# A change to a kernel

A Trainium2 kernel in raw Bass. Each change is traced through the code before it is run; then its result is given, and at the end why.

## The inputs

From the reference program:

~~~python
D_MODEL = 2048
BATCH = 1
SEQ = 512
DEPTH = 1
DEC_BATCH = 8
DEC_SEQ = 1
PAST_LEN = 256
PAGE_SIZE = 128
HEAD_DIM = 64
N_HEADS = 16
D_ATTN = N_HEADS * HEAD_DIM
D_CONV = D_MODEL - D_ATTN
CONV_W = 3
DIL_STEPS = 128
DILATIONS = (1, 4, 16)
WINDOWS = tuple(DIL_STEPS * d for d in DILATIONS)
W_MAX = max(WINDOWS)
N_BUCKETS = 32
MAX_EXACT = N_BUCKETS // 2
MAX_DIST = W_MAX
D_FF = ((8 * D_MODEL + 2) // 3 + 255) // 256 * 256
D_PLE = 256
EPS = 1e-6
SPLITS = [D_ATTN, 2 * D_ATTN, 3 * D_ATTN, 3 * D_ATTN + D_CONV, 3 * D_ATTN + 2 * D_CONV]
D_IN = 3 * D_ATTN + 3 * D_CONV
kernel_name = "hymba_dilated_swa_shortconv_step"
_drawn_inputs = setup_inputs
def setup_inputs(seed: int = 0) -> dict:
    key = jax.random.key(seed)
    ks = jax.random.split(key, 24)
    f32 = jnp.float32
    nrm = lambda k, shape, s=1.0: jax.random.normal(k, shape, f32) * s
    gain = lambda k, shape: 1.0 + 0.05 * jax.random.normal(k, shape, f32)
    L_buf = min(W_MAX, PAST_LEN)
    return {
        "x_prompt": nrm(ks[0], (BATCH, SEQ, D_MODEL)),
        "x_sample": nrm(ks[1], (DEC_BATCH, DEC_SEQ, D_MODEL)),
        "p_prompt": nrm(ks[2], (DEPTH, BATCH, SEQ, D_PLE)),
        "p_sample": nrm(ks[3], (DEPTH, DEC_BATCH, DEC_SEQ, D_PLE)),
        "cache_k": nrm(ks[4], (DEPTH, DEC_BATCH, L_buf, N_HEADS, HEAD_DIM)),
        "cache_v": nrm(ks[5], (DEPTH, DEC_BATCH, L_buf, N_HEADS, HEAD_DIM)),
        "state_conv": nrm(ks[6], (DEPTH, DEC_BATCH, CONV_W - 1, D_CONV)),
        "rel_bias": nrm(ks[7], (N_BUCKETS, N_HEADS), 0.5),
        "g_mix": gain(ks[8], (DEPTH, D_MODEL)),
        "w_in": nrm(ks[9], (DEPTH, D_MODEL, D_IN), D_MODEL ** -0.5),
        "q_norm": gain(ks[10], (DEPTH, HEAD_DIM)),
        "k_norm": gain(ks[11], (DEPTH, HEAD_DIM)),
        "conv_w": nrm(ks[12], (DEPTH, CONV_W, D_CONV), CONV_W ** -0.5),
        "g_attn_out": gain(ks[13], (DEPTH, D_ATTN)),
        "g_conv_out": gain(ks[14], (DEPTH, D_CONV)),
        "w_out": nrm(ks[15], (DEPTH, D_ATTN + D_CONV, D_MODEL), (D_ATTN + D_CONV) ** -0.5),
        "g_ffn": gain(ks[16], (DEPTH, D_MODEL)),
        "w_gate": nrm(ks[17], (DEPTH, D_MODEL, D_FF), D_MODEL ** -0.5),
        "w_up": nrm(ks[18], (DEPTH, D_MODEL, D_FF), D_MODEL ** -0.5),
        "w_down": nrm(ks[19], (DEPTH, D_FF, D_MODEL), D_FF ** -0.5),
        "g_ple": gain(ks[20], (DEPTH, D_MODEL)),
        "w_ple_gate": nrm(ks[21], (DEPTH, D_MODEL, D_MODEL), D_MODEL ** -0.5),
        "w_ple_proj": nrm(ks[22], (DEPTH, D_PLE, D_MODEL), D_PLE ** -0.5),
    }
def setup_inputs(seed=0):
    import zlib
    import numpy as np
    out = dict(_drawn_inputs(seed))
    spreads = {}
    factors = {'g_ple': 21.502}
    for name, (base, spread) in spreads.items():
        noise = np.random.default_rng([zlib.crc32(name.encode()), seed]).standard_normal(out[name].shape)
        drawn = base * np.exp(spread * noise) if base else spread * noise
        out[name] = __import__('jax').numpy.asarray(drawn.astype(out[name].dtype))
    for name, factor in factors.items():
        out[name] = (out[name] * factor).astype(out[name].dtype)
    return out
~~~

## The kernel

This version passes the check below. Parts that the changes do not touch are left out, as marked.

~~~python
from contextlib import ExitStack
import numpy as np
import concourse.bass as bass
from concourse import mybir
F32 = mybir.dt.float32
F32R = mybir.dt.float32r
ALU = mybir.AluOpType
ACT = mybir.ActivationFunctionType
X = mybir.AxisListType.X
P = 128
D_MODEL, SEQ, DEC, PAST = 2048, 512, 8, 256
HEADS, HD = 16, 64
D_ATTN = HEADS * HD
D_CONV = D_MODEL - D_ATTN
# ... lines 15 to 17 left out
EPS = 1e-6
MASKED = -1e30
T = SEQ + DEC
HALF = T // 2
KT = D_MODEL // P
KA = D_ATTN // P
KC = D_CONV // P
QB = SEQ // P
KU = 8
UNIT = KU * P
RAW, HILO = 2, 4
# ... lines 29 to 33 left out
DOWN = ((4,), (7, 7), (8, 7), (6, 5))
# ... lines 35 to 40 left out
KINDS = (V_, K_, Q_, H_, C_, B_)
PAIR_UNITS = 2 * len(KINDS)
# ... lines 43 to 45 left out
G_UNITS = 7 * PAIRS
U_D = U_G + G_UNITS
# ... lines 48 to 52 left out
T_CONV = KA * len(KINDS)
# ... lines 54 to 57 left out
ROWS = dict(mix=0, ffn=KT, ple=2 * KT, attn=3 * KT, conv=3 * KT + KA, taps=3 * KT + KA + KC)
ROWS["q"] = ROWS["taps"] + 3 * KC
ROWS["k"] = ROWS["q"] + 1
N_ROWS = ROWS["k"] + 1
SQ_X = 0
SQ_CONV = SQ_X + 2 * (KC + KA - 1)
# ... lines 64 to 66 left out
N_X, N_CONV, N_ATTN, N_FFN, N_PLE = range(1, 6)
# ... lines 68 to 89 left out
class Span:
    def __init__(self, first, per=0, turn=0):
        assert first % HILO == 0 and per % HILO == 0
        self.first, self.per, self.turn = first, per, turn
    def count(self, u):
        return self.turn * self.per + (self.first + u + 1)
    def landed(self, u):
        first = self.first - G_UNITS if self.first >= U_D else self.first
        return self.turn * (16 * self.per // RAW) + 16 * ((first + u) // RAW + 1)
def build(nc, x_prompt, x_sample, p_prompt, p_sample, cache_k, cache_v, state_conv, rel_bias, g_mix,
# ... lines 100 to 111 left out
    def sem(name):
        return ctx.enter_context(nc.semaphore(name))
# ... lines 114 to 116 left out
    whi = sb("whi", [P, HILO, UNIT], F32R)
    wlo = sb("wlo", [P, HILO, UNIT], F32R)
    cols = sb("cols", [P, N_ROWS])
    ident = sb("ident", [P, P])
    ones = sb("ones", [P, P])
    rstd = sb("rstd", [P, T])
    gsq = sb("gsq", [P, T])
# ... lines 124 to 126 left out
    state_t = sb("state_t", [P, KC, 2 * DEC])
    row = tmp[0:2 * DEC, 3, 0:ROW_W]
    conv, gate_t, sq, qk_rstd = (tmp[:, n, :] for n in range(4))
# ... lines 130 to 137 left out
    acc_conv, acc_attn = sums[:, 0, :], sums[:, 1, :]
# ... lines 139 to 151 left out
    u_t = sb("u_t", [P, 2 + T], scope=mix)
# ... lines 153 to 191 left out
    last = ExitStack()
# ... lines 193 to 208 left out
    after = ExitStack()
# ... lines 210 to 219 left out
    def mixed(t):
# ... lines 221 to 234 left out
    aux = ctx.enter_context(nc.psum_tensor("aux", [P, 4, 512], F32))
    BANK_S, BANK_D, BANK_T, BANK_O = range(4)
# ... lines 237 to 245 left out
    aux_sum = (aux.rearrange("p b f -> p (b f)")[:, 0:2 * (1024 - HALF)]
               .rearrange("p (h t) -> p h t", h=2)[:, :, 0:HALF])
# ... lines 248 to 250 left out
    s_unit = sem("unit_multiplied")
    s_read = sem("product_read")
    s_x = sem("operand_tile_split")
# ... lines 254 to 262 left out
    s_sq, s_ssq, s_root, s_inv = sem("squared"), sem("heads_summed"), sem("root_ready"), sem("inverse_ready")
    s_qk, s_cols = sem("qk_normed"), sem("sample_cols")
    s_qkhi, s_khi2, s_qk2 = sem("qk_hi"), sem("k_hi_doubled"), sem("qk_split")
    s_nat, s_natsb, s_vhi, s_v2 = sem("nat_transposed"), sem("nat_copied"), sem("v_hi"), sem("v_split")
    s_u, s_tap, s_conv = sem("u_ready"), sem("conv_tap"), sem("conv_ready")
    s_ident, s_sqs, s_zero, s_pad = (sem("identity_cleared"), sem("squares_step"), sem("squares_cleared"),
                                     sem("u_padded"))
    d_v, d_k, d_small = sem("v_stored"), sem("k_stored"), sem("small_stored")
    l_skew = sem("skew_landed")
    s_score, s_biased, s_nmax, s_exp = sem("scores"), sem("biased"), sem("row_max_negated"), sem("exponentials")
    s_rden, s_prob, s_pt, s_pthi, s_pt2, s_pv, s_o = (sem("row_sum_inverted"), sem("probabilities"),
                                                      sem("probs_transposed"), sem("probs_hi"), sem("probs_split"),
                                                      sem("values_weighted"), sem("attention_read"))
    l_kc, l_vc, l_row = sem("cached_k_landed"), sem("cached_v_landed"), sem("row_bias_landed")
    s_qb, s_mul, s_key, s_str, s_row, s_sexp, s_pc, s_spv, s_out = (
# ... lines 278 to 283 stand in the diff
    s_h = sem("h_tile_summed")
    s_hsq, s_hsum = sem("h_tile_squared"), sem("h_squares_added")
    s_sig, s_f, s_fhi = sem("sigmoid"), sem("hidden_step"), sem("hidden_hi")
    d_h = [sem(f"h_stored{g}") for g in range(4)]
    d_fhi, d_flo = sem("hidden_hi_stored"), [sem(f"hidden_lo_stored{i}") for i in range(2)]
    l_f = [sem(f"hidden_landed{c}") for c in range(CHUNKS)]
    l_11, l_21, l_12 = sem("block11_landed"), sem("block21_landed"), sem("block12_landed")
# ... lines 291 to 302 left out
    def _(sp):
        def load(at, u, w, k0, nk, col, width=P):
            if not (at.first + u < RAW):
                sp.wait_ge(s_wlo, at.count(u) - RAW)
                sp.sem_inc(s_freed, 1)
            sp.dma_start(wraw[:, u % RAW, 0:nk * width].rearrange("p (k m) -> p k m", k=nk),
                         w[k0 * P:(k0 + nk) * P, bass.ds(col, width)].rearrange("(k p) m -> p k m", p=P)
# ... lines 310 to 314 left out
        def pair(at, j, first=False):
# ... lines 316 to 325 left out
        pair(FIRST, 0, first=True)
# ... lines 327 to 341 left out
        def block_pair(i, first=False, last=False):
# ... lines 343 to 361 left out
        sp.wait_ge(s_out, 4 * KA)
        block_pair(0, first=True)
# ... lines 364 to 377 left out
        for m in range(2, KT):
            load(Span(U_D), m, w_down, 0, DOWN[0][0], m * P)
            if m == 4:
                sp.wait_ge(s_unit, U_D)
# ... lines 382 to 400 left out
            load(Span(U_PLE), i, w_ple_proj, 0, KP, i * PT * P, PT * P)
        with sp.Fori(0, KT // 2) as i:
            at = Span(U_GATE, 4, i)
            for b in range(2):
                load(at, 2 * b, w_ple_gate, 0, KU, i * (2 * P) + b * P)
                load(at, 2 * b + 1, w_ple_gate, KU, KU, i * (2 * P) + b * P)
# ... lines 407 to 421 stand in the diff
                    mm(acc[:, slot, h, 0:HALF], w_h, x[:, 0, h * HALF:(h + 1) * HALF], start=begin, stop=False)
                for h in range(2):
# ... lines 424 to 430 stand in the diff
            return done
        def products(out, hi, lo, rhi, rlo, begin, end):
            mm(out, hi, rhi, start=begin, stop=False)
            mm(out, hi, rlo, start=False, stop=False)
            return mm(out, lo, rhi, start=False, stop=end)
        def attention(a, g, final=False):
            if g in (3, 5, 7, 9):
# ... lines 438 to 444 left out
                for kb in (0, q0 + 1, *range(1, q0 + 1)):
                    skip = kb > q0
                    done = products(aux[:, BANK_O, (q0 + skip) * P:(q0 + 2) * P], vhi[:, kb, :], vlo[:, kb, :],
# ... lines 448 to 450 left out
            if 1 <= g <= 8:
                c = g - 1
                if c == 0:
                    pe.wait_ge(s_natsb, 5 * a + 5)
# ... lines 455 to 457 left out
                for kb in range(c % QB + 1):
                    done = nc.tensor.transpose(aux[:, BANK_T, kb * P:(kb + 1) * P],
                                               prob[:, c % 2, kb * P:(kb + 1) * P], ident[:, :])
                done.then_inc(s_pt, 1)
            if g <= 7:
                e, qb = g // QB, g % QB
                if g == 0:
                    pe.wait_ge(s_root, 2 * a + 2)
# ... lines 466 to 497 left out
            if g == 9:
                if not final:
                    pe.wait_ge(s_root, 2 * a + 3)
# ... lines 501 to 504 left out
        def heads(j, a, g):
            if g == 8:
# ... lines 507 to 509 left out
                else:
                    pe.wait_ge(s_nroot, N_X)
                pe.wait_ge(s_sq, 2 * j + 1)
                spread_sum(headsum, sq).then_inc(s_ssq, 1)
            if g == 9:
                pe.wait_ge(s_root, 2 * j + 1)
                pe.wait_ge(s_sq, 2 * j + 2)
                spread_sum(headsum, sq).then_inc(s_ssq, 1)
            if g == 10:
# ... lines 519 to 521 left out
                pe.wait_ge(s_read, 6 * j + 3)
# ... lines 523 to 526 left out
            if g == 11:
                if a is not None:
                    pe.wait_ge(s_out, 4 * a + 2)
                pe.wait_ge(s_natsb, 5 * j + 2)
                pe.wait_ge(s_qk, 2 * j + 1)
                pe.wait_ge(s_u, j + 1)
# ... lines 533 to 537 left out
        def pair(at, j, a):
            for g in range(PAIR_UNITS):
# ... lines 540 to 542 left out
                if g % 2 == 0 and (a is not None or n >= 2):
                    pe.wait_ge(s_read, 6 * j + (n - 1))
# ... lines 545 to 547 left out
                if a is None and g == 4:
                    pe.wait_ge(s_cp0, 5)
                    pe.wait_ge(s_xsq, QB + 1)
# ... lines 551 to 553 left out
                    nc.tensor.transpose(aux[:, BANK_D, 0:DEC], gsq[0:DEC, QB:QB + 1].broadcast_to([DEC, P]),
                                        ident[0:DEC, 0:DEC]).then_inc(s_nsum, 1)
# ... lines 556 to 558 left out
        def transpose_x(t):
# ... lines 560 to 563 left out
            for b in range(QB):
                done = nc.tensor.transpose(aux[:, t % 4, b * P:(b + 1) * P], x_nat[:, b, t * P:(t + 1) * P], ident[:, :])
# ... lines 566 to 568 left out
        def small_inputs():
# ... lines 570 to 572 left out
            for t in range(KC):
                nc.tensor.transpose(aux[:, BANK_O, t * 2 * DEC:(t + 1) * 2 * DEC],
                                    state_nat[:, t * P:(t + 1) * P], ident[0:2 * DEC, 0:2 * DEC])
            pe.wait_ge(l_rows, 16 * 9)
            nc.tensor.transpose(aux[:, BANK_T, 0:N_ROWS - KT], gain_rows[:, :],
                                ident[0:N_ROWS - KT, 0:N_ROWS - KT])
            pe.wait_ge(l_table, 32)
            for h in range(2):
                done = mm(aux[0:HEADS, BANK_S + h, 0:BIAS_W // 2], rel[:, :],
# ... lines 582 to 585 left out
        nc.tensor.transpose(acc[:, 1, 1, 0:KT], mix_rows[:, :], ident[0:KT, 0:KT]).then_inc(s_tr0, 1)
        pe.wait_ge(l_xs, 16)
        for t in range(KT):
            done = nc.tensor.transpose(acc[:, 1, 0, t * DEC:(t + 1) * DEC], xs_nat[:, t * P:(t + 1) * P],
                                       ident[0:DEC, 0:DEC])
        done.then_inc(s_tr0, 1)
        for t in range(KU):
            transpose_x(t)
        pair(FIRST, 0, None)
# ... lines 595 to 613 stand in the diff
        with pe.Fori(0, 4) as i:
            at = Span(U_ATTN, 4, i)
            for b in range(4):
                pe.wait_ge(s_read, i * 4 + (T_ATTN + b - 1))
                unit(at, b, mixed, range(KC, KT), b % 2, True, True, (s_x, KT + KC + 1) if b == 0 else None)
        def triples(w, u, pairs, ready=False):
            to = bank(BANK_OF[u])
            for p in pairs:
                if ready:
                    pe.wait_ge(s_xp, p + 1)
                hi, lo, n = x_parts(p)
                w_h = whi[:, w % HILO, p * P:(p + 1) * P]
                w_l = wlo[:, w % HILO, p * P:(p + 1) * P]
                mm(to, w_h, hi[:, n, X_OF[u], :], start=p == 0, stop=False)
                mm(to, w_h, lo[:, n, X_OF[u], :], start=False, stop=False)
                done = mm(to, w_l, hi[:, n, X_OF[u], :], start=False, stop=p == KP2 - 1)
            return done
        def gate_up(at, it, r, fresh=False):
            first = fresh and r == 0
            if first:
                for u in (0, 1, 3):
                    pe.wait_ge(s_wlo, at.count(u))
                    if u != 1:
                        pe.wait_ge(s_read, T_D - 1 + u // 3)
                    triples(u, u, range(EARLY), ready=True)
            for u in range(7):
                w = 7 * r + u
                pe.wait_ge(s_wlo, at.count(w))
                if not first:
# ... lines 643 to 656 left out
                done.then_inc(s_unit, 1)
                if first and u == 1:
                    pe.wait_ge(s_hsum, KT - 1)
                    spread_sum(ones, acc_h).then_inc(s_nsum, 1)
# ... lines 661 to 675 left out
        def down_units(c, part):
            n0 = sum(DOWN[c][:part])
            return lambda n: f_slot(c, n), range(n0, n0 + DOWN[c][part])
        pe.wait_ge(l_f[0], 16 * DOWN[0][0])
        for b in range(4):
# ... lines 681 to 684 left out
            else:
                pe.wait_ge(s_read, T_D + b - 1)
            unit(Span(U_D), b, *down_units(0, 0), b % 2, True, True)
        with pe.Fori(1, KT // 4) as i:
            for b in range(4):
                pe.wait_ge(s_read, i * 4 + (T_D + b - 1))
                unit(Span(U_D, 4, i), b, *down_units(0, 0), b % 2, True, True)
        for c in range(1, CHUNKS):
# ... lines 693 to 695 left out
            with pe.Fori(0, KT // 2) as i:
                at = Span(U_CHUNK[c], 4, i)
                for b in range(2):
                    pe.wait_ge(s_read, i * 2 + (T_D + c * KT + b - 1))
# ... lines 700 to 702 left out
        at = Span(U_PLE)
        for i in range(KT // PT):
            pe.wait_ge(s_wlo, at.count(i))
            for n in range(PT):
# ... lines 707 to 709 left out
                pe.wait_ge(s_read, T_PLE + m - 1)
# ... lines 711 to 717 left out
                done.then_inc(s_unit if n == PT - 1 else s_pm, 1)
        pe.wait_ge(s_x, 3 * KT)
        pe.wait_ge(s_sqs, SQ_PLE)
# ... lines 721 to 746 left out
    def _(act):
        on = nc.scalar.activation
        def split(at, u, width=UNIT):
            act.wait_ge(landed[u % RAW], at.landed(u))
            if not (at.first + u < HILO):
                act.wait_ge(s_unit, at.count(u) - HILO)
            on(whi[:, u % HILO, 0:width], wraw[:, u % RAW, 0:width], ACT.Copy).then_inc(s_whi, 1)
        def root_of(tile, width):
            return on(halves(tile[:, :]), aux_sum, ACT.Sqrt, bias=EPS, scale=1.0 / width)
        def attention(a, g):
            if 1 <= g <= 8:
                c = g - 1
                w = (c % QB + 1) * P
                act.wait_ge(s_pt, 8 * a + (c + 1))
                if c >= 2:
                    act.wait_ge(s_pv, 4 * a + c // 2)
                on(pthi[:, 0:c % QB + 1, c % 2, :], aux[:, BANK_T, 0:w].rearrange("p (k f) -> p k f", f=P), ACT.Copy
                   ).then_inc(s_pthi, 1)
            if g <= 7:
                w = (g % QB + 1) * P
                act.wait_ge(s_nmax, 8 * a + (g + 1))
                on(prob[:, g % 2, 0:w], prob[:, g % 2, 0:w], ACT.Exp, bias=stats[:, 0:1],
                   accum_out=stats[:, 1:2]).then_inc(s_exp, 1)
            if g == 5:
                act.wait_ge(s_row, 5 * a + 2)
                on(row[:, :], row[:, :], ACT.Exp, bias=row_stats[:, 0:1], accum_out=row_stats[:, 1:2]
                   ).then_inc(s_sexp, 1)
        def q_hi(j, fresh=False):
            act.wait_ge(s_qk, 2 * j + 2)
            if fresh:
                act.wait_ge(d_spill, 64)
            on(q_both[0][0:HD, :], q_t[0:HD, 0:SEQ], ACT.Copy)
            on(q_both[1][HD:P, :], q_t[HD:P, 0:SEQ], ACT.Copy).then_inc(s_qkhi, 1)
        def heads(j, a, g, last):
# ... lines 781 to 785 left out
            if g == 8:
# ... lines 787 to 789 left out
                root_of(qk_rstd, HD).then_inc(s_root, 1)
                act.wait_ge(s_read, 6 * j + 3)
# ... lines 792 to 803 left out
            if g == 9:
                act.wait_ge(s_ssq, 2 * j + 2)
                root_of(qk_rstd, HD).then_inc(s_root, 1)
            if g == 10:
# ... lines 808 to 812 left out
                on(v_nat[:, :, :], aux[:, BANK_T, :].rearrange("p (b f) -> p b f", b=QB), ACT.Copy).then_inc(s_natsb, 1)
                on(small_nat[0:DEC, 0, :], aux[0:DEC, BANK_O, 0:P], ACT.Copy).then_inc(s_natsb, 1)
# ... lines 815 to 818 left out
                act.wait_ge(s_natsb, 5 * j + 1)
                on(vhi[:, :, :], v_nat[:, :, :], ACT.Copy).then_inc(s_vhi, 1)
            if g == 11:
# ... lines 822 to 826 left out
                on(k_nat[:, :, :], aux[:, BANK_T, :].rearrange("p (b f) -> p b f", b=QB), ACT.Copy).then_inc(s_natsb, 1)
                on(small_nat[0:DEC, 1, :], aux[0:DEC, BANK_O, P:2 * P], ACT.Copy).then_inc(s_natsb, 1)
                on(small_nat[0:DEC + 2, 2, :], aux[0:DEC + 2, BANK_O, 2 * P:3 * P], ACT.Copy).then_inc(s_natsb, 1)
        def pair(at, j, a, last=False):
            for g in range(PAIR_UNITS):
                split(at, g + HILO)
                if a is None and g == 4:
                    act.wait_ge(s_nsum, N_X)
                    on(rstd[:, 0:SEQ], aux[:, BANK_S, :], ACT.Sqrt, bias=EPS, scale=1.0 / D_MODEL)
                    on(rstd[:, SEQ:T], aux[:, BANK_D, 0:DEC], ACT.Sqrt, bias=EPS, scale=1.0 / D_MODEL
                       ).then_inc(s_nroot, 1)
# ... lines 838 to 840 left out
                if last and g == 10:
                    act.wait_ge(s_unit, U_CONV - 1)
# ... lines 843 to 845 left out
        def conv_hi(c):
            operand_hi(c, hid[:, KA + c, :], ROWS["conv"] + c).then_inc(s_xhi, 1)
# ... lines 848 to 856 left out
        on(cols[:, 0:KT], acc[:, 1, 1, 0:KT], ACT.Copy).then_inc(s_cp0, 1)
        act.wait_ge(s_tr0, 2)
        on(hid[:, :, SEQ:T], acc[:, 1, 0, 0:KT * DEC].rearrange("p (t b) -> p t b", b=DEC), ACT.Copy).then_inc(s_cp0, 1)
        def x_hi(t):
            act.wait_ge(s_xt, t + 1)
            operand_hi(t, hid[:, t, :], ROWS["mix"] + t).then_inc(s_xhi, 1)
        for t in range(KT):
# ... lines 864 to 869 left out
            if t in START_SPLITS:
                split(FIRST, START_SPLITS.index(t))
        x_hi(KT - 1)
        def square_x(b):
            if b > 0:
                act.wait_ge(s_xsq, b)
            on(x_trash, x_nat[:, b, :], ACT.Square, accum_out=gsq[:, b:b + 1]).then_inc(s_xsq, 1)
# ... lines 877 to 879 left out
        on(cols[:, KT:N_ROWS], aux[:, BANK_T, 0:N_ROWS - KT], ACT.Copy).then_inc(s_cp0, 1)
        on(state_t[:, :, :], aux[:, BANK_O, 0:KC * 2 * DEC].rearrange("p (t b) -> p t b", t=KC), ACT.Copy
           ).then_inc(s_cp0, 1)
        on(bias_sb.rearrange("h (a w) -> h a w", a=2), aux[0:HEADS, BANK_S:BANK_D + 1, 0:BIAS_W // 2], ACT.Copy
           ).then_inc(s_cp0, 1)
        for b in range(2, QB):
            square_x(b)
        act.wait_ge(s_xsq, QB)
        on(x_trash[0:DEC, :], xs_nat[:, :], ACT.Square, accum_out=gsq[0:DEC, QB:QB + 1]).then_inc(s_xsq, 1)
        pair(FIRST, 0, None)
        with act.Fori(0, KA - 2) as a:
            pair(Span(PAIR_UNITS, PAIR_UNITS, a), a + 1, a)
        pair(Span((KA - 1) * PAIR_UNITS), KA - 1, KA - 2, last=True)
# ... lines 893 to 910 stand in the diff
            if i == 14:
                act.wait_ge(s_nsum, N_ATTN)
                root_of(rstd_attn, D_ATTN).then_inc(s_nroot, 1)
        def block_hi(at, it, r, v):
            w = 7 * r + v
            nn = it * 4 + r
# ... lines 917 to 928 left out
            act.wait_ge(s_unit, at.count(w) - HILO)
            on(whi[:, w % HILO, :], source, ACT.Copy).then_inc(s_whi, 1)
        def half_scaled(p):
# ... lines 932 to 934 left out
            g0 = ROWS["ffn"] + 2 * p
            on(b12[:, p % 2, :], hid[:, 2 * p, HALF:T], ACT.Copy, scale=cols[:, g0:g0 + 1]).then_inc(s_b12, 1)
        def parts_hi(p):
            hi, _, n = x_parts(p)
            g0 = ROWS["ffn"] + 2 * p
            on(hi[:, n, 0, :], hid[:, 2 * p, 0:HALF], ACT.Copy, scale=cols[:, g0:g0 + 1])
            on(hi[:, n, 1:3, :], halves(hid[:, 2 * p + 1, :]), ACT.Copy, scale=cols[:, g0 + 1:g0 + 2])
            act.wait_ge(s_parts, 4 * p + 4)
            on(hi[:, n, 3:6, :], parts[p % 2][:, 0:3, :], ACT.Copy)
            on(hi[:, n, 6, :], parts[p % 2][:, 3, :], ACT.Copy, scale=-1.0).then_inc(s_xphi, 1)
        for i in range(KT):
# ... lines 946 to 956 left out
            on(acc_h if i == 0 else gsq[:, :], hid[:, i, :], ACT.Square).then_inc(s_hsq, 1)
        act.wait_ge(s_unit, U_G)
# ... lines 959 to 962 left out
        def gate_up(at, it, r, fresh=False, last=False):
            i = it * 2 + r // 2
            gate_set = tmp[:, r // 2 * 2:r // 2 * 2 + 2, :]
            first = fresh and r == 0
            for u in range(7):
                w = 7 * r + u
                act.wait_ge(s_unit, at.count(w))
# ... lines 970 to 990 left out
                if first and u == 2:
                    act.wait_ge(s_nsum, N_FFN)
                    root_of(rstd, D_MODEL).then_inc(s_nroot, 1)
# ... lines 994 to 1013 left out
        def first_copy(i, b):
            m = i * 4 + b
            act.wait_ge(s_unit, m + (U_D + 1))
            on(halves(hid[:, m, :]), acc_of(b % 2), ACT.Copy).then_inc(s_read, 1)
# ... lines 1018 to 1025 left out
        for c in range(1, CHUNKS):
# ... lines 1027 to 1031 left out
            with act.Fori(0, KT // 2) as i:
# ... lines 1033 to 1035 left out
                for b in range(2):
                    split(at, HILO + 2 + b)
                    if c == CHUNKS - 1:
                        m = i * 2 + b
                        act.wait_ge(s_read, i * 2 + (T_PLE - KT + b + 1))
                        on(slots_b[:, bass.ds(m + 1, 1), 0, :].squeeze(1), hid[:, m, :], ACT.Copy,
                           scale=cols[:, bass.ds(m + ROWS["ple"], 1)]).then_inc(s_xhi, 1)
# ... lines 1043 to 1076 left out
    def _(dve):
        V = nc.vector
        def split(at, u, width=UNIT):
            dve.wait_ge(s_whi, at.count(u))
            V.tensor_tensor(wlo[:, u % HILO, 0:width], wraw[:, u % RAW, 0:width],
                            whi[:, u % HILO, 0:width].bitcast(F32), ALU.subtract).then_inc(s_wlo, 1)
# ... lines 1083 to 1087 left out
        def attention(a, g, final=False):
# ... lines 1089 to 1133 left out
            if g == 5:
                dve.wait_ge(l_row, 16 * a + 16)
                dve.wait_ge(s_str, 2 * a + 1)
                V.scalar_tensor_tensor(row[:, :], aux[0:2 * DEC, BANK_D, 0:ROW_W], HD ** -0.5, row_bias[:, :],
                                       ALU.mult, ALU.add).then_inc(s_row, 1)
                dve.wait_ge(s_row, 5 * a + 1)
                V.tensor_reduce(row_stats[:, 0:1], row[:, :], X, ALU.max, negate=True).then_inc(s_row, 1)
            if g == 6:
                dve.wait_ge(s_sexp, a + 1)
                V.reciprocal(row_stats[:, 2:3], row_stats[:, 1:2]).then_inc(s_row, 1)
                dve.wait_ge(s_row, 5 * a + 3)
                V.tensor_scalar(row[:, :], row[:, :], row_stats[:, 2:3], None, ALU.mult).then_inc(s_row, 1)
                dve.wait_ge(s_row, 5 * a + 4)
                V.tensor_scalar(new_diag[:, :], ident[0:2 * DEC, 0:2 * DEC], row[:, PAST:PAST + 1], None,
                                ALU.mult).then_inc(s_row, 1)
            if g == 7:
                dve.wait_ge(s_str, 2 * a + 2)
                V.tensor_copy(p_cols.rearrange("p t c -> p (t c)"), aux[:, BANK_D, 0:3 * 2 * DEC]).then_inc(s_pc, 1)
                dve.wait_ge(s_pc, a + 1)
                dve.wait_ge(l_vc, 16 * a + 16)
                for t in range(KCACHE):
                    V.tensor_tensor(cached(t), cached(t), p_cols[:, t, :].rearrange("p (b e) -> p b e", b=DEC)
                                    .unsqueeze(3).broadcast_to([P, DEC, 2, HD]), ALU.mult).then_inc(s_wv, 1)
                dve.wait_ge(s_wv, 3 * a + 2)
                V.tensor_tensor(cached(0), cached(0), cached(1), ALU.add).then_inc(s_wv, 1)
            if g == 8:
                V.tensor_tensor(out_s[:, :, :], qkv_s[:, 2, :].unsqueeze(2).broadcast_to([P, DEC, 2]),
                                p_cols[:, KCACHE, :].rearrange("p (b e) -> p b e", b=DEC), ALU.mult).then_inc(s_out, 1)
            if g == 10:
                dve.wait_ge(s_out, 4 * a + 1)
                dve.wait_ge(s_spv, a + 1)
                if not final:
                    dve.wait_ge(s_root, 2 * a + 4)
                V.tensor_tensor(out_s[:, :, :], out_s[:, :, :],
                                aux[:, BANK_D, 0:DEC].unsqueeze(2).broadcast_to([P, DEC, 2]), ALU.add).then_inc(s_out, 1)
                dve.wait_ge(s_out, 4 * a + 2)
                for e in range(2):
                    V.tensor_copy(hid[e * HD:(e + 1) * HD, a, SEQ:T], out_s[e * HD:(e + 1) * HD, :, e]).then_inc(s_out, 1)
# ... lines 1172 to 1177 left out
        def norm_q(j, a):
            norm_head(q_t, ROWS["q"], 2 * j + 1)
            V.tensor_copy(qkv_s[:, 0, :], q_t[:, SEQ:T]).then_inc(s_cols, 1)
            if a is not None:
                dve.wait_ge(s_out, 4 * a + 1)
            V.tensor_copy(qkv_s[:, 2, :], v_t[:, SEQ:T]).then_inc(s_cols, 1)
        def q_lo(j):
            dve.wait_ge(s_qkhi, 2 * j + 2)
            for e in range(2):
                rows, others = slice(e * HD, (e + 1) * HD), slice((1 - e) * HD, (2 - e) * HD)
                done = V.tensor_tensor(q_both[e][others, :], q_t[rows, 0:SEQ], q_both[e][rows, :].bitcast(F32),
                                       ALU.subtract)
            done.then_inc(s_qk2, 1)
        def v_lo(j):
            dve.wait_ge(s_vhi, j + 1)
            V.tensor_tensor(vlo[:, :, :], v_nat[:, :, :], vhi[:, :, :].bitcast(F32), ALU.subtract).then_inc(s_v2, 1)
        def heads(j, a, g, last):
            if a is None and g == 5:
                dve.wait_ge(d_bias, 16)
                dve.wait_ge(s_xsq, QB + 1)
                V.memset(u_t[:, 0:2], 0.0).then_inc(s_pad, 1)
                dve.wait_ge(s_nroot, N_X)
                V.reciprocal(rstd[:, :], rstd[:, :]).then_inc(s_ninv, 1)
                dve.wait_ge(s_ninv, N_X)
                dve.wait_ge(s_read, 2)
                for tile in (v_t, k_t):
                    V.tensor_tensor(tile[:, :], tile[:, :], rstd[:, :], ALU.mult).then_inc(s_vk, 1)
            if g == 1:
                dve.wait_ge(s_unit, 12 * j + 2)
                if a is None:
                    dve.wait_ge(s_xsq, 1)
                    V.tensor_copy(halves(v_t[:, :]), acc_of(0)).then_inc(s_read, 1)
                else:
                    scaled(v_t[:, :], 0, rstd).then_inc(s_read, 1)
            if g == 3:
                dve.wait_ge(s_unit, 12 * j + 4)
                if a is None:
                    V.tensor_copy(halves(k_t[:, :]), acc_of(1)).then_inc(s_read, 1)
                else:
                    dve.wait_ge(s_nat, 2 * j)
                    scaled(k_t[:, :], 1, rstd).then_inc(s_read, 1)
            if g == 5:
                dve.wait_ge(s_unit, 12 * j + 6)
                if a is not None:
                    dve.wait_ge(s_qkhi, 2 * j)
                scaled(q_t[:, :], 0, rstd).then_inc(s_read, 1)
            if g == 7:
                dve.wait_ge(s_unit, 12 * j + 8)
                if a is not None:
                    dve.wait_ge(s_conv, j)
                scaled(conv[:, :], 1, rstd).then_inc(s_read, 1)
            if g == 9:
                dve.wait_ge(s_unit, 12 * j + 10)
                scaled(gate_t[:, :], 0, rstd).then_inc(s_read, 1)
                dve.wait_ge(s_read, 6 * j + 5)
                V.tensor_tensor(u_t[:, 2:2 + T], conv[:, :], gate_t[:, :], ALU.mult).then_inc(s_u, 1)
                if not last:
                    norm_q(j, a)
            if g == 8:
                norm_head(k_t, ROWS["k"], 2 * j)
                V.tensor_copy(qkv_s[:, 1, :], k_t[:, SEQ:T]).then_inc(s_cols, 1)
                dve.wait_ge(s_qkhi, 2 * j + 1)
                for e in range(2):
                    rows, others = slice(e * HD, (e + 1) * HD), slice((1 - e) * HD, (2 - e) * HD)
                    for to in (rows, others):
# ... lines 1243 to 1273 stand in the diff
            dve.wait_ge(s_inv, n + 1)
            V.scalar_tensor_tensor(tile[:, :], tile[:, :], cols[:, gain:gain + 1], qk_rstd[:, :],
                                   ALU.mult, ALU.mult).then_inc(s_qk, 1)
# ... lines 1277 to 1289 stand in the diff
        V.memset(ones[:, :], 1.0).then_inc(s_const, 1)
        V.memset(rel[BUCKETS:BUCKETS + 1, :], 1.0).then_inc(s_const, 1)
        V.memset(acc_conv, 0.0).then_inc(s_const, 1)
        V.memset(acc_attn, 0.0).then_inc(s_const, 1)
        for e in range(2):
            for d in range(2):
                V.memset(headsum[e * HD:(e + 1) * HD, d * HD:(d + 1) * HD], float(e == d)).then_inc(s_const, 1)
                V.memset(half_mask[e * HD:(e + 1) * HD, d:d + 1], float(e == d)).then_inc(s_const, 1)
        for t in range(KT):
            if t == 0:
                dve.wait_ge(s_cp0, 2)
            dve.wait_ge(s_xhi, t + 1)
            operand_lo(t, hid[:, t, :], ROWS["mix"] + t).then_inc(s_x, 1)
            if t in START_SPLITS:
                split(FIRST, START_SPLITS.index(t))
        dve.wait_ge(s_const, CONSTANTS)
        pair(FIRST, 0, None)
        with dve.Fori(0, KA - 2) as a:
# ... lines 1308 to 1323 stand in the diff
            scaled(act_t[:, :], i % 2, rstd).then_inc(s_read, 1)
# ... lines 1325 to 1333 stand in the diff
            if i == KT - 1:
                dve.wait_ge(s_nroot, N_ATTN)
                V.reciprocal(rstd_attn[:, :], rstd_attn[:, :]).then_inc(s_ninv, 1)
        def block_sum(at, it, r, n):
            nn = it * 4 + r
            if n == 1:
# ... lines 1340 to 1356 left out
            V.tensor_tensor(out, a, b, ALU.add).then_inc(s_sum, 1)
        def block_lo(at, r, v):
# ... lines 1359 to 1361 left out
            V.tensor_tensor(wlo[:, w % HILO, :], source, whi[:, w % HILO, :].bitcast(F32), ALU.subtract
# ... lines 1363 to 1390 left out
        def parts_lo(p):
# ... lines 1392 to 1405 left out
            V.scalar_tensor_tensor(lo[:, n, 6, :], parts[p % 2][:, 3, :], -1.0, hi[:, n, 6, :].bitcast(F32),
                                   ALU.mult, ALU.subtract).then_inc(s_xp, 1)
        def square_added(m):
# ... lines 1409 to 1411 left out
            V.tensor_tensor(acc_h, acc_h, gsq[:, :], ALU.add).then_inc(s_hsum, 1)
        dve.wait_ge(s_ninv, N_ATTN)
        for m in range(KT):
            dve.wait_ge(s_unit, m + (U_ATTN + 1))
            dve.wait_ge(s_h, m + KT)
            scaled(act_t[:, :], m % 2, rstd_attn).then_inc(s_read, 1)
            dve.wait_ge(s_read, m + (T_ATTN + 1))
            V.tensor_tensor(hid[:, m, :], act_t[:, :], hid[:, m, :], ALU.add).then_inc(s_h, 1)
# ... lines 1420 to 1434 left out
        def hidden_last(i, gate_set):
            dve.wait_ge(s_sc, i * 2 + 2)
            dve.wait_ge(s_f, i * 3 + 1)
            V.tensor_tensor(gate_set, gate_set, up_t[:, :, :], ALU.mult).then_inc(s_f, 1)
# ... lines 1439 to 1441 left out
        def gate_up(at, it, r, fresh=False, last=False):
# ... lines 1443 to 1446 left out
            first = fresh and r == 0
# ... lines 1448 to 1504 left out
        for c in range(1, CHUNKS):
# ... lines 1506 to 1512 left out
            with dve.Fori(0, KT // 2) as i:
# ... lines 1514 to 1516 left out
                for b in range(2):
# ... lines 1518 to 1529 left out
                    if c == CHUNKS - 1:
                        slot = slots_b[:, bass.ds(m + 1, 1), :, :].squeeze(1)
# ... lines 1532 to 1569 left out
    def _(pool):
# ... lines 1571 to 1590 left out
        def attention(a, fresh=False):
            load_values(a)
            if fresh:
                store_skew(8, 10)
                store_skew(10, 12)
            pool.wait_ge(s_row, 5 * a + 1)
            apart()
            load_bias(a + 1)
            if fresh:
                store_skew(12, 14)
            pool.wait_ge(s_spv, a + 1)
            apart()
            load_keys(a + 1)
            if fresh:
                store_skew(14, 16)
            pool.wait_ge(s_biased, 8 * a + 8)
            apart()
            if fresh:
                pool.wait_ge(d_skew, 16 * KA)
            load_skew(a + 1)
            pool.wait_ge(s_o, 2 * a + 2)
            pool.wait_ge(s_out, 4 * a + 4)
            add_squares(acc_attn, hid[:, a, :], 4 * a + (SQ_X + 2))
# ... lines 1614 to 1635 left out
        def gains(name, count, source):
            first = ROWS[name] - KT
# ... lines 1638 to 1777 left out
~~~

## The check

Each version is built for the chip and then run in the instruction-level simulator with its race detector on. The run must end, and the outputs must be finite and agree with the reference within bounds. A version can fail by a data race, a semaphore race, a deadlock, NaN or inf, wrong values, a read of memory that it has not written, or a refusal by the build. The simulator fills memory that was never written with NaN and refuses most reads of bytes that still belong to an earlier tile.

## Change 1, to the kernel above

~~~diff
--- before.py
+++ after.py
@@ -278,6 +278,7 @@
         sem("q_spread"), sem("keys_times_q"), sem("key_scores"), sem("samples_transposed"),
         sem("row_step"), sem("row_exponentials"), sem("prob_columns"), sem("cached_values_weighted"),
         sem("sample_step"))
+    s_wide = sem("conv_rstd_spread")
     s_wv = sem("cached_values_times_prob")
     s_nsum, s_nroot, s_ninv = sem("norm_summed"), sem("norm_root"), sem("norm_rstd")
     l_res = [sem(f"residual_landed{i}") for i in range(2)]
@@ -407,15 +408,15 @@
     @block.tensor
     def _(pe):
         mm = nc.tensor.matmul
-        def unit(at, u, operand, tiles, slot, first, last, ready=None, between=None):
+        def unit(at, u, operand, tiles, slot, first, last, ready=None, between=None, n0=0, signal=True):
             pe.wait_ge(s_wlo, at.count(u))
             for n, kt in enumerate(tiles):
                 if between:
                     between(n)
                 if ready:
                     pe.wait_ge(ready[0], ready[1] + n)
-                w_h = whi[:, u % HILO, n * P:(n + 1) * P]
-                w_l = wlo[:, u % HILO, n * P:(n + 1) * P]
+                w_h = whi[:, u % HILO, (n0 + n) * P:(n0 + n + 1) * P]
+                w_l = wlo[:, u % HILO, (n0 + n) * P:(n0 + n + 1) * P]
                 x = operand(kt)
                 begin, end = first and n == 0, last and n == len(tiles) - 1
                 for h in range(2):
@@ -424,7 +425,8 @@
                     mm(acc[:, slot, h, 0:HALF], w_h, x[:, 1, h * HALF:(h + 1) * HALF], start=False, stop=False)
                 for h in range(2):
                     done = mm(acc[:, slot, h, 0:HALF], w_l, x[:, 0, h * HALF:(h + 1) * HALF], start=False, stop=end)
-            done.then_inc(s_unit, 1)
+            if signal:
+                done.then_inc(s_unit, 1)
         def spread_sum(lhs, tile):
             for h in range(2):
                 done = mm(aux_sum[:, h, :], lhs[:, :], tile[:, h * HALF:(h + 1) * HALF], start=True, stop=True)
@@ -595,19 +597,28 @@
         with pe.Fori(0, KA - 1) as a:
             pair(Span(PAIR_UNITS, PAIR_UNITS, a), a + 1, a)
         at = Span(U_CONV)
-        for i in range(KT):
+        for i in range(2):
             pe.wait_ge(s_read, T_CONV + i - 1)
-            unit(at, i, mixed, range(KC), i % 2, True, True, (s_x, KT + 1) if i == 0 else None)
-            if i == 0:
-                pe.wait_ge(s_sqs, SQ_CONV)
-                pe.wait_ge(s_root, 2 * KA)
-                pe.wait_ge(s_natsb, 5 * KA)
-                mm(aux[:, BANK_D, 0:HALF], ones[:, :], acc_conv[:, 0:HALF], start=True, stop=True)
-                mm(aux[:, BANK_O, 0:HALF], ones[:, :], acc_conv[:, HALF:T], start=True, stop=True).then_inc(s_nsum, 1)
-            if i == 1:
-                pe.wait_ge(s_nroot, N_CONV)
-            if 1 <= i <= PAIR_UNITS:
-                attention(KA - 1, i - 1, final=True)
+            unit(at, i, mixed, range(KC - 1), i, True, False, (s_x, KT + 1) if i == 0 else None, signal=False)
+        unit(at, 0, mixed, (KC - 1,), 0, False, True, (s_x, KT + KC), n0=KC - 1)
+        pe.wait_ge(s_sqs, SQ_CONV)
+        pe.wait_ge(s_root, 2 * KA)
+        pe.wait_ge(s_out, 4 * KA - 2)
+        for b in range(QB):
+            mm(aux[:, BANK_D, b:b + 1], acc_conv[:, b * P:(b + 1) * P], ones[:, 0:1], start=True, stop=True)
+        mm(aux[0:DEC, BANK_D, QB:QB + 1], acc_conv[:, SEQ:T], ones[:, 0:1], start=True, stop=True).then_inc(s_nsum, 1)
+        unit(at, 1, mixed, (KC - 1,), 1, False, True, n0=KC - 1)
+        pe.wait_ge(s_ninv, N_CONV)
+        pe.wait_ge(s_natsb, 5 * KA)
+        for b in range(QB):
+            nc.tensor.transpose(aux[:, BANK_O, b * P:(b + 1) * P], gsq[:, b:b + 1].broadcast_to([P, P]), ident[:, :])
+        nc.tensor.transpose(aux[:, BANK_D, 0:DEC], gsq[0:DEC, QB:QB + 1].broadcast_to([DEC, P]),
+                            ident[0:DEC, 0:DEC]).then_inc(s_wide, 1)
+        for i in range(2, KT):
+            pe.wait_ge(s_read, T_CONV + i - 1)
+            unit(at, i, mixed, range(KC), i % 2, True, True)
+            if 2 <= i <= PAIR_UNITS + 1:
+                attention(KA - 1, i - 2, final=True)
             if i == 14:
                 pe.wait_ge(s_sqs, SQ_ATTN)
                 spread_sum(ones, acc_attn).then_inc(s_nsum, 1)
@@ -893,18 +904,19 @@
         at = Span(U_CONV)
         act.wait_ge(s_conv, KC)
         conv_hi(KC - 1)
-        q_hi(KA - 1)
         for i in range(KT):
             split(at, i + HILO)
             if i == 0:
                 act.wait_ge(s_nsum, N_CONV)
-                on(rstd[:, 0:HALF], aux[:, BANK_D, 0:HALF], ACT.Sqrt, bias=EPS, scale=1.0 / D_CONV)
-                on(rstd[:, HALF:T], aux[:, BANK_O, 0:HALF], ACT.Sqrt, bias=EPS, scale=1.0 / D_CONV).then_inc(s_nroot, 1)
-            if 1 <= i <= PAIR_UNITS:
-                attention(KA - 1, i - 1)
+                on(gsq[:, 0:QB], aux[:, BANK_D, 0:QB], ACT.Sqrt, bias=EPS, scale=1.0 / D_CONV)
+                on(gsq[0:DEC, QB:QB + 1], aux[0:DEC, BANK_D, QB:QB + 1], ACT.Sqrt, bias=EPS, scale=1.0 / D_CONV
+                   ).then_inc(s_nroot, 1)
+                q_hi(KA - 1)
+            if 2 <= i <= PAIR_UNITS + 1:
+                attention(KA - 1, i - 2)
             if i < KA - 1:
                 operand_hi(KC + i, hid[:, i, :], ROWS["attn"] + i).then_inc(s_xhi, 1)
-            if i == 11:
+            if i == 12:
                 act.wait_ge(s_o, 2 * KA)
                 act.wait_ge(s_out, 4 * KA)
                 operand_hi(KT - 1, hid[:, KA - 1, :], ROWS["attn"] + KA - 1).then_inc(s_xhi, 1)
@@ -1243,31 +1255,35 @@
                         done = V.tensor_tensor(k_lo2[to, e, :], k_t[rows, 0:SEQ], k_hi2[rows, e, :].bitcast(F32),
                                                ALU.subtract)
                 done.then_inc(s_qk2, 1)
-            if g == 10:
-                def tap(t):
-                    return cols[:, bass.ds(j + (ROWS["taps"] + t * KC), 1)]
-                old = state_t[:, j, :].rearrange("p (b t) -> p b t", t=2)
-                if a is None:
-                    dve.wait_ge(s_pad, 1)
-                dve.wait_ge(s_u, j + 1)
-                V.tensor_scalar(conv[:, :], u_t[:, 2:2 + T], tap(2), None, ALU.mult).then_inc(s_tap, 1)
-                for n, t in enumerate((1, 0)):
-                    dve.wait_ge(s_tap, 5 * j + (2 * n + 1))
-                    V.scalar_tensor_tensor(conv[:, 0:SEQ], u_t[:, t:t + SEQ], tap(t), conv[:, 0:SEQ],
-                                           ALU.mult, ALU.add).then_inc(s_tap, 1)
-                    V.scalar_tensor_tensor(conv[:, SEQ:T], old[:, :, t], tap(t), conv[:, SEQ:T],
-                                           ALU.mult, ALU.add).then_inc(s_tap, 1)
+            if g == 10 and not last:
+                conv_taps(j, a)
                 v_lo(j)
-                if not last:
-                    q_lo(j)
+                q_lo(j)
             if g == 11:
                 dve.wait_ge(s_unit, 12 * j + 12)
                 scaled(gate_t[:, :], 1, rstd).then_inc(s_read, 1)
+                if last:
+                    v_lo(j)
+                    conv_taps(j, a)
                 dve.wait_ge(s_read, 6 * j + 6)
                 dve.wait_ge(s_tap, 5 * j + 5)
                 if a is None:
                     dve.wait_ge(d_spill, 64)
                 V.tensor_tensor(hid[:, j + KA, :], conv[:, :], gate_t[:, :], ALU.mult).then_inc(s_conv, 1)
+        def conv_taps(j, a):
+            def tap(t):
+                return cols[:, bass.ds(j + (ROWS["taps"] + t * KC), 1)]
+            old = state_t[:, j, :].rearrange("p (b t) -> p b t", t=2)
+            if a is None:
+                dve.wait_ge(s_pad, 1)
+            dve.wait_ge(s_u, j + 1)
+            V.tensor_scalar(conv[:, :], u_t[:, 2:2 + T], tap(2), None, ALU.mult).then_inc(s_tap, 1)
+            for n, t in enumerate((1, 0)):
+                dve.wait_ge(s_tap, 5 * j + (2 * n + 1))
+                V.scalar_tensor_tensor(conv[:, 0:SEQ], u_t[:, t:t + SEQ], tap(t), conv[:, 0:SEQ],
+                                       ALU.mult, ALU.add).then_inc(s_tap, 1)
+                V.scalar_tensor_tensor(conv[:, SEQ:T], old[:, :, t], tap(t), conv[:, SEQ:T],
+                                       ALU.mult, ALU.add).then_inc(s_tap, 1)
         def norm_head(tile, gain, n):
             dve.wait_ge(s_root, n + 1)
             V.reciprocal(qk_rstd[:, :], qk_rstd[:, :]).then_inc(s_inv, 1)
@@ -1277,13 +1293,18 @@
             dve.wait_ge(s_qk, n + 1)
         def pair(at, j, a, last=False):
             for g in range(PAIR_UNITS):
-                split(at, g + HILO)
+                if not (last and g == PAIR_UNITS - 1):
+                    split(at, g + HILO)
                 if a is not None:
                     attention(a, g)
                 heads(j, a, g, last)
                 if last and g == 10:
                     for c in range(KC - 1):
                         conv_lo(c)
+            if last:
+                conv_lo(KC - 1)
+                split(at, PAIR_UNITS - 1 + HILO)
+                norm_q(KA - 1, KA - 2)
         def conv_lo(c):
             dve.wait_ge(s_xhi, KT + c + 1)
             operand_lo(c, hid[:, KA + c, :], ROWS["conv"] + c).then_inc(s_x, 1)
@@ -1308,16 +1329,17 @@
             pair(Span(PAIR_UNITS, PAIR_UNITS, a), a + 1, a)
         pair(Span((KA - 1) * PAIR_UNITS), KA - 1, KA - 2, last=True)
         at = Span(U_CONV)
-        conv_lo(KC - 1)
-        norm_q(KA - 1, KA - 2)
-        q_lo(KA - 1)
         for i in range(KT):
             m = (KA + i) % KT
             split(at, i + HILO)
             if i == 0:
                 dve.wait_ge(s_nroot, N_CONV)
-                V.reciprocal(rstd[:, :], rstd[:, :]).then_inc(s_ninv, 1)
-                dve.wait_ge(s_ninv, N_CONV)
+                V.reciprocal(gsq[:, 0:QB], gsq[:, 0:QB])
+                V.reciprocal(gsq[0:DEC, QB:QB + 1], gsq[0:DEC, QB:QB + 1]).then_inc(s_ninv, 1)
+                dve.wait_ge(s_wide, 1)
+                V.tensor_copy(rstd[:, 0:SEQ], aux[:, BANK_O, :])
+                V.tensor_copy(rstd[:, SEQ:T], aux[:, BANK_D, 0:DEC]).then_inc(s_wide, 1)
+                dve.wait_ge(s_wide, 2)
             dve.wait_ge(s_unit, U_CONV + i + 1)
             if i > 0:
                 dve.wait_ge(s_h, i)
@@ -1325,9 +1347,11 @@
             dve.wait_ge(s_read, T_CONV + i + 1)
             dve.wait_ge(l_res[i % 2], 16 * (i // 2 + 1))
             V.tensor_tensor(hid[:, m, :], act_t[:, :], res[:, i % 2, :], ALU.add).then_inc(s_h, 1)
-            if 1 <= i <= PAIR_UNITS:
-                attention(KA - 1, i - 1, final=True)
-            if i < KA - 1 or i == 11:
+            if i == 1:
+                q_lo(KA - 1)
+            if 2 <= i <= PAIR_UNITS + 1:
+                attention(KA - 1, i - 2, final=True)
+            if i < KA - 1 or i == 12:
                 t = min(i, KA - 1)
                 dve.wait_ge(s_xhi, KT + KC + t + 1)
                 operand_lo(KC + t, hid[:, t, :], ROWS["attn"] + t).then_inc(s_x, 1)
~~~

### Trace

1. Hunks in order.
 - New semaphore `s_wide`.
 - `unit` gains `n0` (weight column offset) and `signal`.
 - PE conv phase: units 0 and 1 run seven of KC=8 tiles, then the eighth. The squares of `acc_conv` go to BANK_D columns 0..4. Transposes of `gsq` go to BANK_O and BANK_D. Attention moves to i=2..13.
 - ACT: root into `gsq`, `q_hi` moved to i=0, attention moved, `i == 11` becomes 12.
 - DVE: `conv_taps` factored out, `v_lo`, `conv_lo`, `norm_q` and the last `split` reordered. Reciprocal on `gsq`, copies to `rstd`, `q_lo` moved to i=1, attention moved.

2. Matmul legality and shape. `mm(aux[:, BANK_D, b:b+1], acc_conv[:, b*P:(b+1)*P], ones[:, 0:1])` gives out[t,0] = sum over p of acc_conv[p,t], one column per token block, 128 rows. The decode block gives 8 rows at column 4. All are start=True on disjoint columns of one bank. Each start clears bits, not data, so no finished column is lost. HALF=260, and aux is F32 at 512 per bank, so every column fits.

3. Accumulation in units 0 and 1. `acc[:, slot, h, 0:HALF]` takes `first=True, last=False` for tiles 0..6, then `first=False, last=True` for tile 7. With `n0=KC-1` the weights are columns 896..1024 of slot `u % HILO`, correct for tile 7. Slots 0 and 1 lie in different acc banks, so unit 1's start does not clear unit 0's bits. The matmuls between them write aux only.

4. Unit signalling. The partial calls use `signal=False`; the closing calls increment `s_unit` for 0 and then 1. ACT's `split(at, i + HILO)` waits `s_unit >= at.count(u) - HILO`, that is U_CONV+i+1. At i=0 it needs unit 0 complete. DVE waits `U_CONV + i + 1`, as before.

5. Ready counts. `(s_x, KT + 1)` with seven tiles waits KT+1..KT+7; unit 0's tail waits KT+KC. Unit 1's first seven follow unit 0's in the PE queue, and its tail follows the KT+KC wait. DVE issues conv_lo 0..6 at g==10 and conv_lo(7) after g==11, in s_x order. Do later units lose a wait? They issue after those waits.

6. Can DVE supply conv_lo(7) without a cycle? DVE in the last pair does: g=11 attention, heads, conv_lo(7), which waits `s_xhi >= KT+8`. ACT's `conv_hi(KC - 1)` waits `s_conv >= KC`, incremented in DVE g==11 heads. ACT reaches this after its pair loop, whose g=11 split is `split(at, 11+HILO)`, needing unit 11 of the pair. ACT does not wait on the DVE split there. `if last and g == 10: act.wait_ge(s_unit, U_CONV - 1)` precedes the earlier conv_hi; that is unit index 10 of the pair, which PE reaches.

7. The DVE split for slot g+HILO=15 (conv unit 3) moves after heads 11. Does anything in heads g=11 need it? `dve.wait_ge(s_unit, 12 * j + 12)` needs pair unit 11, whose split was issued at g=7. PE needs conv units 0..3 at s_wlo: 0..2 from g=8..10, 3 only by i=3. No cycle. `s_wlo` order stays the same, and ACT reuses raw after `landed`, gated by SP on s_wlo.

8. `v_lo` in the last pair: s_vhi comes from ACT g==10, which needs PE g=10 transposes; PE reaches these with DVE's `norm_q` not involved (`s_read`, `6*j+3`). Moving v_lo and taps after `scaled(gate_t, 1)` raises a hazard: taps read u_t and write `conv`, and do not read `gate_t`; u_t was formed at g=9 from conv and the old gate. `scaled` writes gate_t after that product in the DVE queue, and DVE's own wait on `s_out` at `4*a+2` in attention g==10 stands between the two. `conv_taps` waits `s_u >= j+1`, and the product waits `s_tap >= 5*j+5`. The taps total five increments. The wait on `s_tap 5j+1` after the first scale and `5j+3` after the second pair are unchanged.

9. Does anybody wait for v_lo or taps earlier? PE g=11 waits `s_out, 4*a+2`, `s_natsb, 5*j+2`, `s_qk, 2*j+1` and `s_u, j+1`; none needs taps. Attention(KA-2) ran in the pair with its own v split. Does vlo still get read by it? PE attention(a, g) values are issued by g=9, and the old v_lo at g=10 already came before this later place.

10. `norm_q(KA-1, KA-2)` now sits before the conv phase but after conv_lo(7) and split. It waits `s_root >= 2*KA` through norm_head(n = 2j+1). In g==9 ACT issues `root_of(qk_rstd...)` after `s_ssq 2j+2`; unchanged. It also waits `s_out >= 4*a+1` with a=KA-2, given by DVE attention g=8 in the pair. Order on DVE was conv_lo(7), norm_q before too, with the split now between them.

11. PE wait `s_out >= 4*KA - 2` = 30. For a=KA-2=6, attention increments s_out at g=8 (25), g=10 (26, then 27 and 28). So after all of a=6, s_out is 28. 30 = 4*7+2 requires a=7's first two increments. Those come in DVE attention(7, 8) and (7, 10), which run at i=10 and i=12 of the conv loop. Must 4*KA be checked? KA = D_ATTN // P = 1024/128 = 8, so 4*KA-2 = 30, and a runs 0..7, with `sp.wait_ge(s_out, 4 * KA)` = 32 the total.

12. Does the counting hold? Each a contributes: g==8 one, g==10 one, then two tensor_copies, total 4, agreeing with `s_out, 4*a+4` on pool and 4*KA=32 overall. PE's `attention` and `heads` use `4 * a + 2` for BANK_D read. For a=KA-2 the same condition is 4*(KA-2)+2 = 4*KA-6 = 26. The new wait is 4 larger. Could left-out lines add increments? DVE attention g 0..4 is unprinted, but `dve.wait_ge(s_out, 4 * a + 1)` right after the g==8 increment fixes the count at one by then per round, and `4a+2` after the next.

13. Is 30 reachable before PE passes? DVE after its pair loop enters i=0: `split(at, 4)`, then `dve.wait_ge(s_nroot, N_CONV)`. s_nroot N_CONV comes from ACT at i=0, which waits `s_nsum >= N_CONV`, which comes from PE's matmuls after the `s_out` wait. DVE therefore cannot reach attention(7, 8). PE waits for s_out=30, ACT for s_nsum, DVE for s_nroot: a cycle, unless a=7's first two increments are earlier.

14. Is attention(KA-1) anywhere earlier? Pairs: FIRST has a=None; `Fori(0, KA-2)` calls pair(.., a+1, a) with a=0..5; the last uses a=KA-2=6. So a=7 runs only in the conv loop. PE itself runs attention(7) after this wait too. The question is then whether s_out's count is really 28. Is the sample step perhaps shifted? Pool's attention waits `s_out >= 4*a+4` in round a, PE's heads waits `4*a+2` in g==11 with the same a, and the printed g==10 block waits `4a+1` then `4a+2` then loops e in range(2) with `.then_inc(s_out, 1)` on each. Total for a=6 is 28.

15. Remaining places. DVE reciprocals on `gsq` columns touch [128,4] and [8,1], both written by ACT; the Trainium skill's same-queue caution is met by waits. The first reciprocal carries no increment, but the second's follows in a strict FIFO. `s_wide` 1 is PE's, 2 DVE's, ordered. ACT `q_hi` at i=0 follows `s_qk 2j+2` from norm_q, which precedes DVE's wait, so it closes.

16. Forecast: the wait `pe.wait_ge(s_out, 4 * KA - 2)` asks for increments of attention(7) that can only come after this same wait has passed. It stands on every schedule, ahead of any data question. Riskiest to the reading is an unseen s_out increment in the omitted DVE lines, but the exact waits `4a+1` and `4a+4` leave it no room. A deadlock is the outcome.

Verdict before the run: it deadlocks (chance of passing: 4 in 100).

### Result

The version deadlocked.

~~~text
DeadlockException: Deadlock detected!
simulate(): machine quiescent with 46 timeline(s) still parked — deadlock:
  core 0 I-11260: parked on SemWait { wait: SyncWait { sync_type: semaphore, id: 187, ant_name: Some("h_tile_summed"), wait_mode: sem_ge_imm, wait_value: Some(1), wait_reg: None }, receive_overhead_ns: 8 }
  core 0 I-247: parked on SemWait { wait: SyncWait { sync_type: semaphore, id: 103, ant_name: Some("weights_split"), wait_mode: sem_ge_reg, wait_value: None, wait_reg: Some("SP_tmp_244") }, receive_overhead_ns: 0 }
  core 0 I-2595: parked on SemWait { wait: SyncWait { sync_type: semaphore, id: 179, ant_name: Some("sample_step"), wait_mode: sem_ge_imm, wait_value: Some(30), wait_reg: None }, receive_overhead_ns: 29 }
  core 0 I-7269: parked on SemWait { wait: SyncWait { sync_type: semaphore, id: 182, ant_name: Some("norm_summed"), wait_mode: sem_ge_imm, wait_value: Some(2), wait_reg: None }, receive_overhead_ns: 8 }
[cut]
~~~

## Trying a fix

Steps 11 and 13 found it: `sample_step` parked at 30 is `s_out` at `4 * KA - 2`; `norm_summed` parked at 2 is `N_CONV`. The last pair ends round KA-2, so freeing BANK_D needs 4 * (KA - 1) - 2 = 26.

~~~diff
--- before.py
+++ after.py
@@ -604,5 +604,5 @@
         pe.wait_ge(s_sqs, SQ_CONV)
         pe.wait_ge(s_root, 2 * KA)
-        pe.wait_ge(s_out, 4 * KA - 2)
+        pe.wait_ge(s_out, 4 * (KA - 1) - 2)
         for b in range(QB):
             mm(aux[:, BANK_D, b:b + 1], acc_conv[:, b * P:(b + 1) * P], ones[:, 0:1], start=True, stop=True)
~~~

Round 6 raises `s_out` to 26 when DVE has read BANK_D for the last time, and nothing in that round needs the conv norm, so PE passes and `s_nsum`, `s_nroot` and `s_ninv` follow. The squares, roots and `s_read` order the reuse of `gsq` and the banks. The remaining risk is a hazard of the moved taps or of `gsq` with a line left out; the printed waits make it modest. Chance of passing: 84 in 100.

The patched version passed the check.

The pass confirms that the threshold of 30 was the fault and that no second one stood behind it in the simulator; the patched version was not run on a chip. The patch cures the fault and gives up nothing. It adds no order either: PE has already waited for 26 in `heads` at g == 11 of the last pair, so the run does not show that the patched line is needed. The try's list of what orders the reuse is incomplete: PE also waits for `s_ninv` before it transposes `gsq` and overwrites BANK_D, and for `s_natsb` at `5 * KA` before it writes BANK_O.

## Why change 1 failed

A wait never ends when its count cannot be reached without increments that can come only after the wait has passed; the rule comes from the code. Before the change, `s_natsb`, `s_root` and `heads`' wait at g == 11 stood before the bank's reuse, with no demand on round 7. A chip would likely hang too (not run), as the Trainium skill's page on debugging hangs lists unsatisfiable semaphore waits as a cause.

The trace in hindsight. The forecast was right, by the true cause. Steps 11, 13 and 14 decided it.

Step 8 is false in "`5j+3` after the second pair": one scale and the first pair make three, so that wait stands before the second pair. Step 12 is unsupported in "PE's `attention` and `heads` use `4 * a + 2`": the only printed PE use is in `heads` at g == 11, and much of PE's `attention` is left out. Step 12 is false in "fixes the count", and step 16 in "the exact waits": `wait_ge` sets a minimum, so it excludes no unseen increment; the parked wait at 30 settles that doubt.

Step 3's separate acc banks rest on a left-out shape. Step 15 leans on queue order for the reciprocal without an increment. The patched version keeps the lines of steps 2 to 10 and 15, so the simulator accepted them; the chip stays open.

To carry over. When a change adds a wait on a per-round semaphore ahead of a phase that also runs the last round, count the increments that can arrive before the wait passes, and take a threshold within that count that covers the last access which the wait must order.
